# A change to a kernel

A Trainium2 kernel in Tile for eight cores. Each change is traced through the code before it is run; then its result is given, and at the end why.

## The inputs

From the reference program:

~~~python
D_MODEL = 4096
BATCH = 1
SEQ = 256
DEPTH = 1
CHUNK = 64
WINDOW = 128
WIN_CHUNKS = WINDOW // CHUNK
ATTN_HEAD_DIM = 128
ATTN_Q_HEADS = D_MODEL // 256
ATTN_KV_HEADS = ATTN_Q_HEADS // 4
ATTN_WIDTH = ATTN_Q_HEADS * ATTN_HEAD_DIM
KV_WIDTH = ATTN_KV_HEADS * ATTN_HEAD_DIM
HGRN_HEADS = D_MODEL // 256
HGRN_EXPAND = 128
HGRN_HEAD_V = 128
HGRN_WIDTH = HGRN_HEADS * HGRN_EXPAND
HGRN_V_WIDTH = HGRN_HEADS * HGRN_HEAD_V
SPLITS = (ATTN_WIDTH, KV_WIDTH, KV_WIDTH, ATTN_WIDTH,
          HGRN_WIDTH, HGRN_WIDTH, HGRN_V_WIDTH, HGRN_V_WIDTH,
          D_MODEL, D_MODEL)
N_IN = int(sum(SPLITS))
SPLIT_POINTS = tuple(int(p) for p in np.cumsum(SPLITS)[:-1])
EPS = 1e-6
kernel_name = "hybrid_swa_sink_hgrn2_gated_merge"
_drawn_inputs = setup_float32
def setup_float32(seed: int = 0) -> dict:
    key = jax.random.key(0)
    ks = jax.random.split(key, 10)
    f32 = jnp.float32
    x = jax.random.normal(ks[0], (BATCH, SEQ, D_MODEL), f32)
    norm_gain = 1.0 + 0.02 * jax.random.normal(ks[1], (DEPTH, D_MODEL), f32)
    w_in = jax.random.normal(ks[2], (DEPTH, D_MODEL, N_IN), f32) * D_MODEL ** -0.5
    attn_sinks = 0.5 * jax.random.normal(ks[3], (DEPTH, ATTN_Q_HEADS), f32)
    lb_logits = jax.random.normal(ks[4], (DEPTH + 1, HGRN_WIDTH), f32)
    hgrn_norm_gain = 1.0 + 0.02 * jax.random.normal(ks[5], (DEPTH, HGRN_V_WIDTH), f32)
    w_up_attn = jax.random.normal(ks[6], (DEPTH, ATTN_WIDTH, D_MODEL), f32) * ATTN_WIDTH ** -0.5
    w_up_hgrn = jax.random.normal(ks[7], (DEPTH, HGRN_V_WIDTH, D_MODEL), f32) * HGRN_V_WIDTH ** -0.5
    w_out = jax.random.normal(ks[8], (DEPTH, D_MODEL, D_MODEL), f32) * D_MODEL ** -0.5
    final_norm_gain = 1.0 + 0.02 * jax.random.normal(ks[9], (D_MODEL,), f32)
    return {"x": x, "norm_gain": norm_gain, "w_in": w_in, "attn_sinks": attn_sinks,
            "lb_logits": lb_logits, "hgrn_norm_gain": hgrn_norm_gain,
            "w_up_attn": w_up_attn, "w_up_hgrn": w_up_hgrn, "w_out": w_out,
            "final_norm_gain": final_norm_gain}
def setup_float32(seed=0):
    import zlib
    import numpy as np
    out = dict(_drawn_inputs(seed))
    spreads = {}
    factors = {'norm_gain': 5.871, 'attn_sinks': 8.0, 'hgrn_norm_gain': 8.0, 'final_norm_gain': 2.81}
    for name, (base, spread) in spreads.items():
        noise = np.random.default_rng([zlib.crc32(name.encode()), seed]).standard_normal(out[name].shape)
        drawn = base * np.exp(spread * noise) if base else spread * noise
        out[name] = __import__('jax').numpy.asarray(drawn.astype(out[name].dtype))
    for name, factor in factors.items():
        out[name] = (out[name] * factor).astype(out[name].dtype)
    return out
def setup_inputs():
    return {k: jnp.asarray(v).astype(jnp.bfloat16) for k, v in setup_float32(0).items()}
~~~

## The kernel

This version passes the check below.

~~~python
import numpy as np
import concourse.bass as bass
from concourse import mybir
from concourse.masks import make_identity
from concourse.libnrt import PhysicalAddress, get_dma_mask_from_physical, logical_to_physical_core_id
BF = mybir.dt.bfloat16
F32 = mybir.dt.float32
U8 = mybir.dt.uint8
ALU = mybir.AluOpType
ACT = mybir.ActivationFunctionType
AX = mybir.AxisListType
C8 = ("core_a", "core_b", "hbm")
EPS = 1e-6
SCALE = 128 ** -0.5
LEVELS = [64, 32, 16, 8, 4, 2, 1]
def input_shard_spec():
    return {
        "x": (None, None, C8),
        "norm_gain": (None, C8),
        "w_out": (None, None, C8),
        "final_norm_gain": (C8,),
        "attn_sinks": (None, C8),
        "lb_logits": (None, C8),
        "hgrn_norm_gain": (None, C8),
        "w_up_attn": (None, None, C8),
        "w_up_hgrn": (None, None, C8),
    }
def _level_masks():
    s = np.arange(128)[:, None]
    t = np.arange(128)[None, :]
    m = np.zeros((128, len(LEVELS) + 2, 64), np.uint8)
    for i, h in enumerate(LEVELS):
        right = (np.arange(128) // h) % 2 == 1
        m[:, i] = ((s // (2 * h) == t // (2 * h)) & ((s // h) % 2 == 0))[:, right]
    m[:, len(LEVELS):] = np.eye(128, dtype=np.uint8).reshape(128, 2, 64)
    return m
def kernel(tc, ins, outs):
    nc = tc.nc
    ET = mybir.EngineType
    SP, VE, SE, TE, PL = ET.SP, ET.DVE, ET.Activation, ET.PE, ET.Pool
    V, S, P, PE, SY = nc.vector, nc.scalar, nc.gpsimd, nc.tensor, nc.sync
    x = ins["x"][0]
    w_in = ins["w_in"][0]
    out = outs[0][0]
    pidv = V.partition_id()
    masks_d = nc.inline_tensor(_level_masks(), name="masks_d")
    G8 = [list(range(8))]
    with (
        tc.sbuf_pool(name="cst", bufs=1) as c,
        tc.sbuf_pool(name="strm", bufs=6) as strm,
        tc.sbuf_pool(name="tmp", bufs=2) as tmp,
        tc.psum_pool(name="pj", bufs=3) as pj,
        tc.psum_pool(name="sm", bufs=3) as smp,
        tc.psum_pool(name="po", bufs=2) as po,
    ):
        ev_kv = c.tile([128, 8, 256], BF, name="ev_kv")
        ev_a = c.tile([128, 8, 512], BF, tag="ev_a", name="ev_a")
        ev_b = c.tile([128, 8, 512], BF, tag="ev_b", name="ev_b")
        ev_y = [c.tile([128, 8, 256], BF, name=f"ev_y{j}") for j in range(4)]
        ev_o = [c.tile([128, 8, n + 2], BF, name=f"ev_o{t}") for t, n in enumerate((512, 262, 262))]
        ev_xa = c.tile([128, 2, 8, 256], BF, tag="ev_xa", name="ev_xa")
        ev_xb = c.tile([128, 8 * 514], BF, tag="ev_xb", name="ev_xb")
        ev_x = [ev_xa[:, 0], ev_xa[:, 1], ev_xb[:, 0:2048].rearrange("p (r n) -> p r n", r=8), ev_xb[:, 2048:4112].rearrange("p (r n) -> p r n", r=8)]
        shared = [ev_xa[:], ev_xb[:]] + [ev_kv[:], ev_a[:], ev_b[:]] + [e[:] for e in ev_y] + [e[:] for e in ev_o]
        ones_b = c.tile([128, 128], BF, name="ones_b")
        V.memset(ones_b[:], 1.0)
        prm = c.tile([4, 128], BF, name="prm")
        prm2 = c.tile([6, 128], BF, name="prm2")
        identb = c.tile([128, 128], BF, name="identb")
        xr = c.tile([128, 2, 512], BF, name="xr")
        xv = x.rearrange("(t p) d -> p t d", p=128)
        make_identity(nc, identb[:])
        wf = [strm.tile([128, 16, 256], BF, tag="w", name=f"wf{i}") for i in range(2)]
        wq = [strm.tile([128, 16, 256], BF, tag="w", name=f"wqb{i}") for i in range(2)]
        wi = [strm.tile([128, 16, 256], BF, tag="w", name=f"wi{i}") for i in range(2)]
        w_in_j = w_in.rearrange("(r j p) n -> j p r n", j=4, p=128)
        def hload(eng, pid, w, col, j, rs=((0, 4), (4, 8))):
            for r, re in rs:
                k = 8 * (j % 2)
                eng.dma_start(out=w[j // 2][:, k + r:k + re, :], in_=w_in_j[j][:, r:re, bass.ds(pid * 256 + col, 256)])
        def xt(k):
            return ev_x[k % 4][:, k // 4, 0:256]
        xres = c.tile([128, 2, 256], BF, name="xres")
        def wload_in(col, ncols, k0, nk, name, parts=1):
            t = strm.tile([128, nk, ncols], BF, tag="w", name=name)
            n = nk // parts
            for i in range(parts):
                k1 = k0 + n * i
                SY.dma_start(out=t[:, n * i:n * i + n, :], in_=w_in[128 * k1:128 * (k1 + n), bass.ds(col, ncols)].rearrange("(k p) n -> p k n", p=128))
            return t
        ones_f = c.tile([128, 128], F32, name="ones_f")
        P.memset(ones_f[:], 1.0)
        epsc = c.tile([128, 2], F32, name="epsc")
        P.memset(epsc[:, 0:1], EPS)
        P.memset(epsc[:, 1:2], 128 * EPS)
        warm = c.tile([128, 2], F32, name="warm")
        S.activation(warm[:], epsc[:], ACT.Sqrt)
        AT = c.tile([128, 4, 128], BF, name="AT")
        P.memset(AT[:], 0.0)
        vmix = c.tile([128, 2, 128], BF, name="vmix")
        P.memset(vmix[:], 0.0)
        masks = c.tile([128, len(LEVELS) + 2, 64], U8, name="masks")
        sinkb = c.tile([128, 2], BF, name="sinkb")
        gainT = c.tile([128, 4], F32, name="gainT")
        mine = [c.tile([128, 258 if j == 3 else 256], BF, name=f"mine{j}") for j in range(4)]
        fps = [po.tile([128, 256], F32, tag="o", name=f"fps{h}") for h in range(2)]
        qps = [pj.tile([128, 256], F32, tag="p", name=f"qps{h}") for h in range(2)]
        def load_gain():
            prm_ps = smp.tile([128, 4], BF, tag="s", name="prm_ps")
            PE.transpose(prm_ps[:], prm[:], identb[0:4, 0:4])
            V.tensor_copy(gainT[:], prm_ps[:])
        prmT = c.tile([128, 6], F32, name="prmT")
        def load_prm2():
            prm2_ps = smp.tile([128, 6], BF, tag="s", name="prm2_ps")
            PE.transpose(prm2_ps[:], prm2[:], identb[0:6, 0:6])
            V.tensor_copy(prmT[:], prm2_ps[:])
        RB = c.tile([128, 256], F32, name="RB")
        RBh = c.tile([128, 256], F32, name="RBh")
        def make_rb():
            rb_ps = smp.tile([128, 256], F32, tag="s", name="rb_ps")
            for i in range(2):
                PE.matmul(rb_ps[:], ones_b[:], dg[:, i, :, :].rearrange("p t n -> p (t n)"), start=i == 0, stop=i == 1)
            V.tensor_scalar(RBh[:], rb_ps[:], 0.5, None, ALU.mult)
            V.tensor_copy(RB[:], rb_ps[:])
        def proj_w(w0, w1, col, hooks={}):
            ps = pj.tile([128, 256], F32, tag="p", name="pj_ps")
            for k in range(32):
                if k in hooks:
                    hooks[k]()
                wt, kk = (w0, k) if w1 is None else ((w0, k) if k < 16 else (w1, k - 16))
                PE.matmul(ps[:], wt[:, kk, col:col + 128], xt(k), start=k == 0, stop=k == 31)
            return ps
        def wpair(col, name, parts=1):
            return [wload_in(col, 256, 0, 16, name + "0", parts), wload_in(col, 256, 16, 16, name + "1", parts)]
        with tc.collective(replica_groups=G8, shared_outs=shared, sems=16) as cc:
            def bcast(dst, src, i):
                n = cc.remote_dma_broadcast_einops(dst, src, remote_sem=cc.sems[i], repeat="R p f -> S p R f")
                cc.wait_inc(cc.sems[i], n, acquire=[dst])
            fg = tmp.tile([128, 2, 256], F32, tag="f2", name="fg", bufs=4)
            kb = c.tile([128, 2, 256], BF, name="kb")
            def f_evac():
                make_rb()
                ft = tmp.tile([128, 2, 256], F32, tag="f2", name="ft", bufs=4)
                for h in range(2):
                    V.tensor_tensor(ft[:, h, :], fps[h][:], RBh[:], ALU.mult)
                    S.activation(ft[:, h, :], ft[:, h, :], ACT.Tanh)
                    V.tensor_scalar(fg[:, h, :], ft[:, h, :], lc1[:, h:h + 1], lc2[:, h:h + 1], ALU.mult, ALU.add)
                    V.tensor_scalar(kb[:, h, :], fg[:, h, :], -1.0, 1.0, ALU.mult, ALU.add)
            def silu_evac(ps, z, r, h):
                V.tensor_tensor(z[:, h, :], ps[:], RBh[:], ALU.mult)
                th = tmp.tile([128, 256], F32, tag="th", name="th")
                S.activation(th[:], z[:, h, :], ACT.Tanh)
                V.scalar_tensor_tensor(r[:, h, :], th[:], 1.0, z[:, h, :], ALU.add, ALU.mult)
            def silu(col, name, dt, parts=1, hooks=({}, {})):
                w = wpair(col, "w" + name, parts)
                r = c.tile([128, 2, 256], dt, name="r" + name)
                z = tmp.tile([128, 2, 256], F32, tag="f2", name="z" + name, bufs=4)
                for h in range(2):
                    silu_evac(proj_w(w[0], w[1], 128 * h, hooks[h]), z, r, h)
                return r
            def x_piece(j):
                V.tensor_scalar(mine[j][:, 0:256], x_ps[j > 0][:, j, :], gainT[:, j:j + 1], None, ALU.mult)
                bcast(ev_x[j], mine[j][:], 12 + j)
            def head_mm(w, pss, j):
                for r4 in (0, 4):
                    for h in range(2):
                        for r in range(r4, r4 + 4):
                            PE.matmul(pss[h][:], w[j // 2][:, 8 * (j % 2) + r, 128 * h:128 * h + 128], ev_x[j][:, r, 0:256], start=j == 0 and r == 0, stop=j == 3 and r == 7)
            def wi_mm(j):
                for r4 in (0, 4):
                    for t in range(2):
                        for r in range(r4, r4 + 4):
                            PE.matmul(vps[t][:], ev_x[j][:, r, 128 * t:128 * t + 128], wi[j // 2][:, 8 * (j % 2) + r, :], start=j == 0 and r == 0, stop=j == 3 and r == 7)
            warm_ps = pj.tile([128, 128], F32, tag="p", name="warm_ps")
            def warm_up(n):
                for i in range(n):
                    PE.matmul(warm_ps[:], ones_b[:], ones_b[:], start=True, stop=True)
            with tc.manual_schedule(engines={TE, VE, SE, SP}):
                SY.dma_start(out=xr[:, :, 0:128], in_=xv[:, :, 0:128])
                SY.dma_start(out=prm[:], in_=ins["norm_gain"][0].rearrange("(k p) -> k p", p=128))
                SY.dma_start(out=xr[:, :, 128:512], in_=xv[:, :, 128:512])
                pida = S.partition_id()
                hload(S, pida, wf, 7168, 0)
                pid = SY.partition_id()
                S.dma_start(out=prm2[0:4, :], in_=ins["lb_logits"][:, :].rearrange("l (h p) -> (l h) p", p=128))
                S.dma_start(out=prm2[4:6, :], in_=ins["hgrn_norm_gain"][0].rearrange("(h p) -> h p", p=128))
                warm_up(18)
                load_gain()
                x_ps = [smp.tile([128, 4, 256], BF, tag="s", name=f"x_ps{i}") for i in range(2)]
                for j in range(4):
                    if j == 1:
                        warm_up(6)
                    for t in range(2):
                        PE.transpose(x_ps[j > 0][:, j, 128 * t:128 * t + 128], xr[:, t, 128 * j:128 * j + 128], identb[:])
                x_piece(0)
                with nc.allow_low_precision(reason="the sum is kept in fp32 and rounded once when it is written"):
                    for t in range(2):
                        jk = tmp.tile([128, 512], BF, tag="jk", name="jk", bufs=1)
                        S.activation(jk[:], xr[:, t, :], ACT.Square, accum_out=mine[3][:, 256 + t:257 + t])
                V.tensor_copy(wq[0][:, 0, 0:1], mine[0][:, 0:1])
                hload(SY, pid, wq, 5120, 0)
                V.tensor_copy(wf[0][:, 8, 0:1], mine[0][:, 0:1])
                hload(SY, pid, wf, 7168, 1, ((0, 4),))
                hload(SY, pid, wi, 9216, 0)
                warm_up(24)
                vps = [pj.tile([128, 256], F32, tag="p", name="vps0"), smp.tile([128, 256], F32, tag="s", name="vps1")]
                for j in range(4):
                    if j < 3:
                        V.tensor_copy(wf[(j + 1) // 2][:, 8 * ((j + 1) % 2) + 4, 0:1], ev_x[j][:, 0, 0:1])
                        x_piece(j + 1)
                        hload(SY, pid, wf, 7168, j + 1, ((4, 8),))
                        hload(SY, pid, wq, 5120, j + 1)
                        hload(SY, pid, wi, 9216, j + 1)
                        if j < 2:
                            hload(SY, pid, wf, 7168, j + 2, ((0, 4),))
                    if j == 1:
                        SY.dma_start(out=masks[:], in_=masks_d[:, :, :])
                        SY.dma_start(out=sinkb[:], in_=ins["attn_sinks"][:, :].to_broadcast([128, 2]))
                    if j == 2:
                        load_prm2()
                    head_mm(wf, fps, j)
                    if j < 3:
                        head_mm(wq, qps, j)
                        wi_mm(j)
                ss = c.tile([128, 2], F32, name="ss")
                V.tensor_reduce(ss[:], ev_x[3][:, :, 256:258].rearrange("p r t -> p t r"), AX.X, ALU.add)
                rs = c.tile([128, 2], F32, name="rs")
                S.activation(rs[:], ss[:], ACT.Sqrt, bias=epsc[:, 0:1], scale=1.0 / 4096)
                V.reciprocal(rs[:], rs[:])
                dg = c.tile([128, 2, 2, 128], BF, name="dg")
                for t in range(2):
                    V.tensor_scalar(dg[:, 0, t, :], identb[:], rs[:, t:t + 1], None, ALU.mult)
                    V.scalar_tensor_tensor(dg[:, 1, t, :], identb[:], rs[:, t:t + 1], dg[:, 0, t, :], ALU.mult, ALU.subtract)
                hg = c.tile([128, 2], F32, name="hg")
                V.tensor_scalar(hg[:], prmT[:, 4:6], 128.0 ** 0.5, None, ALU.mult)
                lb = c.tile([128, 2], F32, name="lb")
                V.tensor_tensor(lb[:], prmT[:, 2:4], prmT[:, 0:2], ALU.subtract)
                S.activation(lb[:], lb[:], ACT.Exp)
                V.tensor_scalar(lb[:], lb[:], 1.0, None, ALU.add)
                V.reciprocal(lb[:], lb[:])
                V.tensor_scalar(lb[:], lb[:], 2.0 ** -63, None, ALU.max)
                lc1 = c.tile([128, 2], F32, name="lc1")
                V.tensor_scalar(lc1[:], lb[:], -0.5, 0.5, ALU.mult, ALU.add)
                lc2 = c.tile([128, 2], F32, name="lc2")
                V.tensor_tensor(lc2[:], lb[:], lc1[:], ALU.add)
            with tc.manual_schedule(engines={TE, SP}):
                f_evac()
                head_mm(wq, qps, 3)
                wi_mm(3)
                qb = c.tile([128, 2, 256], BF, name="rqb")
                zq = tmp.tile([128, 2, 256], F32, tag="f2", name="zqb", bufs=4)
                for h in range(2):
                    silu_evac(qps[h], zq, qb, h)
                gl = tmp.tile([128, 2, 256], F32, tag="f2", name="gl", bufs=4)
                S.activation(gl[:], fg[:], ACT.Ln)
                Gc = c.tile([128, 2, 256], F32, name="Gc")
                for h in range(2):
                    V.tensor_tensor_scan(Gc[:, h, :], ones_f[:, 0:1].to_broadcast([128, 256]), gl[:, h, :], 0.0, ALU.mult, ALU.add)
                Vh = c.tile([128, 2, 256], BF, name="Vh")
                for t in range(2):
                    V.tensor_scalar(Vh[:, t, :], vps[t][:], rs[:, t:t + 1], None, ALU.mult)
                Gf = Gc[:].rearrange("p h t -> p (h t)")
                kf_ = kb[:].rearrange("p h t -> p (h t)")
                qf_ = qb[:].rearrange("p h t -> p (h t)")
                AXc = c.tile([128, 2, 128], BF, name="AXc")
                osq = c.tile([128, 2, 256], BF, name="osq")
                oun = c.tile([128, 2, 256], F32, name="oun")
                def level(li):
                    h = ([128] + LEVELS + [0])[li]
                    if h:
                        nb = 512 // (2 * h)
                        Gv = Gf.rearrange("p (b u) -> p b u", u=2 * h)
                        D = tmp.tile([128, nb, 2 * h], F32, tag="D", name="D")
                        V.tensor_tensor(D[:], Gv, Gv[:, :, h - 1:h].to_broadcast([128, nb, 2 * h]), ALU.subtract)
                        E = tmp.tile([128, nb, 2 * h], BF, tag="E", name="E")
                        S.activation(E[:, :, h:], D[:, :, h:], ACT.Exp)
                        S.activation(E[:, :, :h], D[:, :, :h], ACT.Exp, scale=-1.0)
                        T = tmp.tile([128, nb, 2 * h], BF, tag="T", name="T", bufs=3)
                        V.tensor_tensor(T[:, :, h:], E[:, :, h:], qf_.rearrange("p (b u) -> p b u", u=2 * h)[:, :, h:], ALU.mult)
                        V.tensor_tensor(T[:, :, :h], E[:, :, :h], kf_.rearrange("p (b u) -> p b u", u=2 * h)[:, :, :h], ALU.mult)
                        L = R = T[:].rearrange("p b u -> p (b u)")
                    else:
                        L, R = kf_, qf_
                    if h == 128:
                        aps = smp.tile([128, 2, 128], F32, tag="s", name="ax_ps")
                        for hd in range(2):
                            PE.matmul(aps[:, hd, :], L[:, 256 * hd:256 * hd + 128], R[:, 256 * hd + 128:256 * hd + 256], start=True, stop=True)
                        V.tensor_copy(AXc[:], aps[:])
                    elif h:
                        nbi = 64 // h
                        aps = smp.tile([128, 4, nbi, h], F32, tag="s", name="al_ps")
                        for i in range(4):
                            PE.matmul(aps[:, i], L[:, 128 * i:128 * i + 128], T[:, nbi * i:nbi * i + nbi, h:], start=True, stop=True)
                        mk = masks[:, li - 1, :].rearrange("p (b u) -> p b u", u=h).unsqueeze(1).to_broadcast([128, 4, nbi, h])
                        V.copy_predicated(AT[:].rearrange("p i (b u) -> p i b u", u=2 * h)[:, :, :, h:], mk, aps[:])
                    else:
                        aps = smp.tile([128, 4, 128], F32, tag="s", name="al_ps")
                        for i in range(4):
                            PE.matmul(aps[:, i, :], L[:, 128 * i:128 * i + 128], R[:, 128 * i:128 * i + 128], start=True, stop=True)
                        mk = masks[:, len(LEVELS):, :].rearrange("p a b -> p (a b)").unsqueeze(1).to_broadcast([128, 4, 128])
                        V.copy_predicated(AT[:], mk, aps[:])
                def h_out():
                    o_ps = smp.tile([128, 2, 256], F32, tag="s", name="o_ps")
                    for hd in range(2):
                        hs = slice(128 * hd, 128 * hd + 128)
                        PE.matmul(o_ps[:, hd, 0:128], Vh[:, 0, hs], AT[:, 2 * hd, :], start=True, stop=True)
                        PE.matmul(o_ps[:, hd, 128:256], Vh[:, 1, hs], AT[:, 2 * hd + 1, :], start=True, stop=False)
                        PE.matmul(o_ps[:, hd, 128:256], Vh[:, 0, hs], AXc[:, hd, :], start=False, stop=True)
                    S.activation(osq[:], o_ps[:], ACT.Square)
                    V.tensor_copy(oun[:], o_ps[:])
                def h_norm():
                    n_ps = smp.tile([128, 512], F32, tag="s", name="n_ps")
                    PE.matmul(n_ps[:], ones_b[:], osq[:].rearrange("p h t -> p (h t)"), start=True, stop=True)
                    rn = tmp.tile([128, 2, 256], F32, tag="f2", name="rn", bufs=4)
                    S.activation(rn[:].rearrange("p h t -> p (h t)"), n_ps[:], ACT.Ln, bias=epsc[:, 1:2])
                    S.activation(rn[:], rn[:], ACT.Exp, scale=-0.5)
                    V.tensor_tensor(oun[:], oun[:], rn[:], ALU.mult)
                w = wpair(pid * 256, "wq", 4)
                qa = c.tile([128, 2, 256], BF, name="qa")
                for h in range(2):
                    ps = proj_w(w[0], w[1], 128 * h, ({}, {8: lambda: level(0), 19: lambda: level(1), 30: lambda: level(2)})[h])
                    V.tensor_tensor(qa[:, h, :], ps[:], RB[:], ALU.mult)
                wkv = wload_in(pid % 2 * 512 + pid // 2 * 128 + 2048, 128, 0, 32, "wkv", 2)
                kvm = c.tile([128, 256], BF, name="kvm")
                ps = proj_w(wkv, None, 0, {9: lambda: level(3), 20: lambda: level(4), 31: lambda: level(5)})
                V.tensor_tensor(kvm[:], ps[:], RB[:], ALU.mult)
                bcast(ev_kv[:], kvm[:], 0)
                vt = c.tile([128, 2, 128], BF, name="vt")
                prb = c.tile([128, 4, 128], BF, name="prb")
                pT = c.tile([128, 4, 128], BF, name="pT")
                oa = c.tile([128, 2, 256], F32, name="oa")
                def att1():
                    kv = c.tile([128, 2, 256], BF, name="kv")
                    V.tensor_copy(kv[:], ev_kv[:, bass.ds(pidv // 2 * 2, 2), :])
                    v_ps = smp.tile([128, 2, 128], BF, tag="s", name="v_ps")
                    for t in range(2):
                        PE.transpose(v_ps[:, t, :], kv[:, 1, 128 * t:128 * t + 128], identb[:])
                    V.tensor_copy(vt[:], v_ps[:])
                    V.tensor_copy(vmix[0:64, :, :], v_ps[0:64, :, :])
                    V.tensor_copy(vmix[64:128, 1, :], v_ps[64:128, 0, :])
                    s_ps = smp.tile([128, 4, 128], F32, tag="s", name="s_ps")
                    for hd in range(2):
                        for t in range(2):
                            PE.matmul(s_ps[:, 2 * hd + t, :], qa[:, hd, 128 * t:128 * t + 128], kv[:, 0, 128 * t:128 * t + 128], start=True, stop=True)
                    for hd in range(2):
                        PE.matmul(s_ps[0:64, 2 * hd + 1, 64:128], qa[:, hd, 128:192], kv[:, 0, 64:128], start=True, stop=True)
                    for hd in range(2):
                        V.memset(s_ps[0:64, 2 * hd, 64:128], -1e30)
                    mx = c.tile([128, 4], F32, name="mx")
                    V.tensor_reduce(mx[:], s_ps[:], AX.X, ALU.max)
                    sk = sinkb[:].unsqueeze(2).to_broadcast([128, 2, 2])
                    nm = c.tile([128, 4], F32, name="nm")
                    V.scalar_tensor_tensor(nm[:].rearrange("p (h t) -> p h t", h=2), mx[:].rearrange("p (h t) -> p h t", h=2), SCALE, sk, ALU.mult, ALU.max)
                    V.tensor_scalar(nm[:], nm[:], -1.0, None, ALU.mult)
                    pr = tmp.tile([128, 4, 128], F32, tag="f2", name="pr", bufs=4)
                    den = c.tile([128, 4], F32, name="den")
                    for i in range(4):
                        S.activation(pr[:, i, :], s_ps[:, i, :], ACT.Exp, bias=nm[:, i:i + 1], scale=SCALE, accum_out=den[:, i:i + 1])
                    es = c.tile([128, 4], F32, name="es")
                    V.tensor_tensor(es[:].rearrange("p (h t) -> p h t", h=2), sk, nm[:].rearrange("p (h t) -> p h t", h=2), ALU.add)
                    S.activation(es[:], es[:], ACT.Exp)
                    V.tensor_tensor(den[:], den[:], es[:], ALU.add)
                    V.reciprocal(den[:], den[:])
                    V.tensor_tensor(prb[:], pr[:], den[:].unsqueeze(2).to_broadcast([128, 4, 128]), ALU.mult)
                def att2():
                    pT_ps = smp.tile([128, 4, 128], BF, tag="s", name="pT_ps")
                    for i in range(4):
                        PE.transpose(pT_ps[:, i, :], prb[:, i, :], identb[:])
                    V.tensor_copy(pT[:], pT_ps[:])
                def att3():
                    oa_ps = smp.tile([128, 2, 256], F32, tag="s", name="oa_ps")
                    for hd in range(2):
                        for t in range(2):
                            PE.matmul(oa_ps[:, hd, 128 * t:128 * t + 64], vmix[:, t, :], pT[:, 2 * hd + t, 0:64], start=True, stop=True)
                            PE.matmul(oa_ps[:, hd, 128 * t + 64:128 * t + 128], vt[:, t, :], pT[:, 2 * hd + t, 64:128], start=True, stop=True)
                    V.tensor_copy(oa[:], oa_ps[:])
                za = silu(pid * 256 + 3072, "za", F32, 1, ({10: lambda: level(6), 21: lambda: level(7)}, {0: lambda: level(8), 14: h_out}))
                zb = silu(pid * 256 + 11264, "zb", F32, 1, ({4: h_norm}, {}))
                aT = c.tile([128, 512], BF, name="aT")
                def attn_done():
                    att3()
                    V.tensor_tensor(aT[:].rearrange("p (h t) -> p h t", h=2), oa[:], za[:], ALU.mult)
                    bcast(ev_a[:], aT[:], 1)
                bT = c.tile([128, 512], BF, name="bT")
                for hd in range(2):
                    V.scalar_tensor_tensor(bT[:, 256 * hd:256 * hd + 256], zb[:, hd, :], hg[:, hd:hd + 1], oun[:, hd, :], ALU.mult, ALU.mult)
                bcast(ev_b[:], bT[:], 2)
                tg = [c.tile([128, 4, 256], F32, name=f"tg{i}") for i in range(2)]
                for i, base in enumerate((13312, 17408)):
                    for q in range(2):
                        w = wpair(pid * 512 + (base + 256 * q), f"wg{i}{q}")
                        for h in range(2):
                            ps = proj_w(w[0], w[1], 128 * h, {(0, 0): {4: att1}, (0, 1): {20: att2}, (1, 0): {8: attn_done}}.get((q, h), {}) if i == 0 else {})
                            V.tensor_tensor(tg[i][:, 2 * q + h, :], ps[:], RBh[:], ALU.mult)
                            S.activation(tg[i][:, 2 * q + h, :], tg[i][:, 2 * q + h, :], ACT.Tanh)
            if True:
                fgain = c.tile([128, 2, 256], BF, name="fgain")
                V.tensor_copy(fgain[:, 0, 0:1], tg[0][:, 1, 0:1])
                V.tensor_copy(xres[:, 0, 0:1], tg[0][:, 1, 0:1])
                SY.dma_start(out=fgain[:], in_=ins["final_norm_gain"][:].rearrange("(o h n) -> o h n", o=1, h=2).to_broadcast([128, 2, 256]))
                SY.dma_start(out=xres[:], in_=xv[:, 0, :].rearrange("p (h n) -> p h n", h=2))
                xr2 = c.tile([128, 2, 256], BF, name="xr2")
                V.tensor_copy(xr2[:, 0, 0:1], tg[0][:, 1, 0:1])
                fgh = c.tile([128, 256], BF, name="fgh")
                for h in range(2):
                    SY.dma_start(out=xr2[64 * h:64 * h + 64, :, :], in_=x[128:256, 256 * h:256 * h + 256].rearrange("(i t) n -> t i n", i=2))
                    V.tensor_scalar(fgh[64 * h:64 * h + 64, :], fgain[64 * h:64 * h + 64, h, :], 0.5, None, ALU.mult)
                V.tensor_scalar(xr2[:], xr2[:], 2.0, None, ALU.mult)
                pair = c.tile([128, 128], BF, name="pair")
                for h in range(2):
                    V.tensor_tensor(pair[:, 64 * h:64 * h + 64], identb[:, 0:64], identb[:, 64:128], ALU.add)
                wup = []
                wua = c.tile([128, 2, 8, 512], BF, tag="xr", name="wua")
                for q in range(2):
                    V.tensor_copy(wua[:, q, 0, 0:1], bT[:, 0:1])
                for i, nme in enumerate(("w_up_attn", "w_up_hgrn")):
                    for q in range(2):
                        t = wua[:, q] if i == 0 else strm.tile([128, 8, 512], BF, tag="w", name=f"wup{i}{q}")
                        SY.dma_start(out=t if i == 0 else t[:], in_=ins[nme][0][1024 * q:1024 * q + 1024, :].rearrange("(k p) n -> p k n", p=128))
                        wup.append(t)
                wo = []
                wov = ins["w_out"][0].rearrange("(r j p) n -> j p r n", j=4, p=128)
                for j in range(4):
                    t = c.tile([128, 8, 512], BF, tag="ev_x" + "ab"[j - 2], name=f"wo{j}") if j >= 2 else strm.tile([128, 8, 512], BF, tag="w", name=f"wo{j}")
                    if j < 3:
                        SY.dma_start(out=t[:], in_=wov[j])
                    wo.append(t)
            for j in range(4):
                pab = []
                for i, ev in enumerate((ev_a, ev_b)):
                    ps = pj.tile([128, 256], F32, tag="p", name="up_ps")
                    for k in range(16):
                        PE.matmul(ps[:], wup[2 * i + k // 8][:, k % 8, 128 * j:128 * j + 128], ev[:, k // 2, 256 * (k % 2):256 * (k % 2) + 256], start=k == 0, stop=k == 15)
                    pab.append(ps)
                t1 = tmp.tile([128, 256], F32, tag="t1", name="t1")
                V.scalar_tensor_tensor(t1[:], tg[0][:, j, :], 1.0, pab[0][:], ALU.add, ALU.mult)
                t2 = tmp.tile([128, 256], F32, tag="t2", name="t2")
                V.scalar_tensor_tensor(t2[:], tg[1][:, j, :], 1.0, pab[1][:], ALU.add, ALU.mult)
                ym = c.tile([128, 256], BF, name=f"ym{j}")
                V.tensor_tensor(ym[:], t1[:], t2[:], ALU.add)
                bcast(ev_y[j][:], ym[:], 3 + j)
                if j == 1:
                    V.tensor_copy(wo[3][:, 0, 0:1], ym[:, 0:1])
                    SY.dma_start(out=wo[3][:], in_=wov[3])
            S.activation(warm[:], tg[1][:, 3, 0:2], ACT.Sqrt, bias=epsc[:, 0:1], scale=0.0)
            def to_rank0(*sends):
                for arm in tc.SwitchCoreId([PL]):
                    me = arm.logical % 8
                    first = arm.logical - me
                    phys = [logical_to_physical_core_id(first + r, arm.node_id_4) for r in range(8)]
                    routes = [get_dma_mask_from_physical(p, phys[0]) for p in phys]
                    root = PhysicalAddress.from_phys(phys[0], node_id=arm.node_id_4)
                    for dst, i, c0, c1 in sends:
                        if me:
                            P.memset(dst[:, 1:, c0:c1], 0.0)
                    for dst, i, c0, c1 in sends:
                        if me:
                            cc.remote_dma(dst[:, me, c0:c1], dst[:, 0, c0:c1], remote_sem=cc.sems[i], pid=root.pnc, routing_id=root.rid, dma_engine_mask=routes[me])
                        else:
                            cc.wait_inc(cc.sems[i], sum(bin(m).count("1") for m in routes[1:]), acquire=[dst[:, 1:, c0:c1]])
            for t in (1, 2):
                P.memset(ev_o[t][:, 0, 0:4], 0.0)
                P.memset(ev_o[t][:, 0, 260:264], 0.0)
            st = c.tile([128, 3], F32, name="st")
            ops = {}
            def out_part(i, c0, cn, js):
                if i not in ops:
                    ops[i] = po.tile([128, cn], F32, tag="o", name=f"out_ps{i}")
                for j in js:
                    for r in range(8):
                        PE.matmul(ops[i][:], ev_y[j][:, r, 0:128], wo[j][:, r, c0:c0 + cn], start=j == 0 and r == 0, stop=j == 3 and r == 7)
            def out_full(i):
                c0 = 256 * i
                xn = c.tile([128, 256], F32, name=f"xn{i}")
                V.scalar_tensor_tensor(xn[:], ops[i][:], 0.5, xres[:, i, :], ALU.mult, ALU.add)
                jk = tmp.tile([128, 256], BF, tag="jk", name="jk3", bufs=1)
                with nc.allow_low_precision(reason="the sum is kept in fp32 and rounded once when it is written"):
                    S.activation(jk[:], xn[:], ACT.Square, accum_out=ev_o[0][:, 0, 512 + i:513 + i])
                V.tensor_tensor(ev_o[0][:, 0, c0:c0 + 256], xn[:], fgain[:, i, :], ALU.mult)
                to_rank0((ev_o[0], 7 + i, c0, c0 + 256 + 2 * i))
            def out_half(i, t, c0, cn):
                ps = po.tile([128, cn], F32, tag="o", name=f"out_ps{i}")
                fused = i == 4
                if fused:
                    for h in range(2):
                        PE.matmul(ps[64 * h:64 * h + 64, :], identb[:, 64 * h:64 * h + 64], xr2[:, t - 1, c0:c0 + cn], start=True, stop=False)
                for j in range(4):
                    for r in range(8):
                        for h in range(2):
                            PE.matmul(ps[64 * h:64 * h + 64, :], ev_y[j][:, r, 64 + 64 * t:128 + 64 * t], wo[j][:, r, 256 * h + c0:256 * h + c0 + cn], start=not fused and j == 0 and r == 0, stop=j == 3 and r == 7)
                src = ps
                if not fused:
                    src = c.tile([128, cn], F32, name=f"xn{i}")
                    V.tensor_tensor(src[:], ps[:], xr2[:, t - 1, c0:c0 + cn], ALU.add)
                q = 260 if c0 else 3
                jk = tmp.tile([128, cn], BF, tag="jk", name="jk3", bufs=1)
                with nc.allow_low_precision(reason="the sum is kept in fp32 and rounded once when it is written"):
                    S.activation(jk[:], src[:], ACT.Square, scale=0.5, accum_out=ev_o[t][:, 0, q:q + 1])
                V.tensor_tensor(ev_o[t][:, 0, 4 + c0:4 + c0 + cn], src[:], fgh[:, c0:c0 + cn], ALU.mult)
                return ev_o[t], 7 + i, 4 + c0 if c0 else 0, 264 if c0 else 4 + cn
            def rstd(t, src):
                S.activation(st[:, t:t + 1], src, ACT.Sqrt, bias=epsc[:, 0:1], scale=1.0 / 4096)
                V.reciprocal(st[:, t:t + 1], st[:, t:t + 1])
            def finish0():
                V.tensor_reduce(st[:, 0:1], ev_o[0][:, :, 512:514], AX.XY, ALU.add)
                rstd(0, st[:, 0:1])
                ob = c.tile([128, 2, 8, 256], BF, tag="ev_a", name="ob0")
                for h in range(2):
                    V.tensor_scalar(ob[:, h, :, :], ev_o[0][:, :, 256 * h:256 * h + 256], st[:, 0:1], None, ALU.mult)
                    (S if h else SY).dma_start(out=out[0:128, :].rearrange("p (r h n) -> h p r n", r=8, h=2)[h], in_=ob[:, h, :, :])
            tots = {}
            def total(t, q, start, stop):
                if start:
                    tots[t] = smp.tile([128, 1], F32, tag="s", name=f"tot{t}")
                for r in range(8):
                    PE.matmul(tots[t][:], pair[:], ev_o[t][:, r, q:q + 1], start=start and r == 0, stop=stop and r == 7)
            def finish(t):
                rstd(t, tots[t][:])
                ob = c.tile([128, 8, 256], BF, tag=f"tg{t - 1}", name=f"ob{t}")
                dst = out[64 + 64 * t:128 + 64 * t, :].rearrange("t (r h n) -> h t r n", r=8, h=2)
                V.tensor_scalar(ob[:], ev_o[t][:, :, 4:260], st[:, t:t + 1], None, ALU.mult)
                for h in range(2):
                    (S if h and t == 2 else SY).dma_start(out=dst[h], in_=ob[64 * h:64 * h + 64])
            with tc.manual_schedule(engines={TE, VE, SE, SP}):
                out_part(0, 0, 256, (0, 1, 2))
                out_part(1, 256, 256, (0,))
                out_part(0, 0, 256, (3,))
                out_full(0)
                out_part(1, 256, 256, (1, 2, 3))
                out_full(1)
                finish0()
                to_rank0(out_half(2, 1, 0, 256))
                to_rank0(out_half(3, 2, 0, 192), out_half(4, 2, 192, 64))
                total(1, 3, True, True)
                finish(1)
                landed = c.tile([128, 8], BF, name="landed")
                V.tensor_copy(landed[:], ev_o[2][:, :, 100])
                V.tensor_copy(landed[:], ev_o[2][:, :, 220])
                total(2, 3, True, False)
                total(2, 260, False, True)
                finish(2)
~~~

## The check

Each version is built for the chip and then run in the instruction-level simulator with its race detector on. The run must end, and the outputs must be finite and agree with the reference within bounds. A version can fail by a data race, a semaphore race, a deadlock, NaN or inf, wrong values, a read of memory that it has not written, or a refusal by the build. The simulator fills memory that was never written with NaN and refuses most reads of bytes that still belong to an earlier tile. Tile gives a tile its slot at its first write; tiles of one tag take their slots in the order in which the code first writes them, while other ready work may be reordered; a deadlock over slots is found when the kernel is built.

## Change 1, to the kernel above

~~~diff
--- before.py
+++ after.py
@@ -213,9 +213,6 @@
                         hload(SY, pid, wi, 9216, j + 1)
                         if j < 2:
                             hload(SY, pid, wf, 7168, j + 2, ((0, 4),))
-                    if j == 1:
-                        SY.dma_start(out=masks[:], in_=masks_d[:, :, :])
-                        SY.dma_start(out=sinkb[:], in_=ins["attn_sinks"][:, :].to_broadcast([128, 2]))
                     if j == 2:
                         load_prm2()
                     head_mm(wf, fps, j)
@@ -321,6 +318,8 @@
                     ps = proj_w(w[0], w[1], 128 * h, ({}, {8: lambda: level(0), 19: lambda: level(1), 30: lambda: level(2)})[h])
                     V.tensor_tensor(qa[:, h, :], ps[:], RB[:], ALU.mult)
                 wkv = wload_in(pid % 2 * 512 + pid // 2 * 128 + 2048, 128, 0, 32, "wkv", 2)
+                SY.dma_start(out=masks[:], in_=masks_d[:, :, :])
+                SY.dma_start(out=sinkb[:], in_=ins["attn_sinks"][:, :].to_broadcast([128, 2]))
                 kvm = c.tile([128, 256], BF, name="kvm")
                 ps = proj_w(wkv, None, 0, {9: lambda: level(3), 20: lambda: level(4), 31: lambda: level(5)})
                 V.tensor_tensor(kvm[:], ps[:], RB[:], ALU.mult)
@@ -374,7 +373,7 @@
                             PE.matmul(oa_ps[:, hd, 128 * t:128 * t + 64], vmix[:, t, :], pT[:, 2 * hd + t, 0:64], start=True, stop=True)
                             PE.matmul(oa_ps[:, hd, 128 * t + 64:128 * t + 128], vt[:, t, :], pT[:, 2 * hd + t, 64:128], start=True, stop=True)
                     V.tensor_copy(oa[:], oa_ps[:])
-                za = silu(pid * 256 + 3072, "za", F32, 1, ({10: lambda: level(6), 21: lambda: level(7)}, {0: lambda: level(8), 14: h_out}))
+                za = silu(pid * 256 + 3072, "za", F32, 2, ({10: lambda: level(6), 21: lambda: level(7)}, {0: lambda: level(8), 14: h_out}))
                 zb = silu(pid * 256 + 11264, "zb", F32, 1, ({4: h_norm}, {}))
                 aT = c.tile([128, 512], BF, name="aT")
                 def attn_done():
@@ -439,7 +438,7 @@
                 ym = c.tile([128, 256], BF, name=f"ym{j}")
                 V.tensor_tensor(ym[:], t1[:], t2[:], ALU.add)
                 bcast(ev_y[j][:], ym[:], 3 + j)
-                if j == 1:
+                if j == 2:
                     V.tensor_copy(wo[3][:, 0, 0:1], ym[:, 0:1])
                     SY.dma_start(out=wo[3][:], in_=wov[3])
             S.activation(warm[:], tg[1][:, 3, 0:2], ACT.Sqrt, bias=epsc[:, 0:1], scale=0.0)
~~~

### Trace

1. The hunks in order.
   - Hunk 1 removes the `j == 1` loads of `masks` and `sinkb` from the SP queue in the first block.
   - Hunk 2 adds both loads after the `wkv` load in the second block (`engines={TE, SP}`).
   - Hunk 3 changes `parts` of `za` from 1 to 2, touching the two strm tiles `wza0` and `wza1` of tag `w`.
   - Hunk 4 moves the touch and load of `wo[3]` (tag `ev_xb`) from `j == 1` to `j == 2` of the up-projection loop.

2. Hunk 1, the writers of `masks`. The tile is `c.tile([128, len(LEVELS) + 2, 64], U8, name="masks")`, which is 9 x 64 = 576 bytes a partition in a pool of one buffer. Unlike `AT` and `vmix`, it has no memset. The removed DMA was its only writer, so the writer is now the one in hunk 2. `sinkb` likewise has only its DMA.

3. Where is `masks` first read? It is read in `level(li)`, through `V.copy_predicated(..., mk, aps[:])`.
   - At li = 0, h = ([128] + LEVELS + [0])[0] = 128. The branch copies into `AXc` and uses no mask.
   - At li = 1, h = 64 and nbi = 1, so `mk` comes from `masks[:, 0, :]`.
   - At li = 2, h = 32 and nbi = 2, so it comes from `masks[:, 1, :]`.
   - At li = 8, h = 0, so it takes `masks[:, 7:, :]`.

4. When are those calls made? The hooks are ordinary Python callables that run inside `proj_w` at `hooks[k]()`. The query projection runs `for h in range(2)` with `({}, {8: lambda: level(0), 19: lambda: level(1), 30: lambda: level(2)})[h]`.
   - With h = 0 there are no hooks.
   - With h = 1, k = 8 calls `level(0)`, k = 19 calls `level(1)` and k = 30 calls `level(2)`.

   All three finish tracing before the line `wkv = wload_in(...)`. The new `masks` DMA stands after that line. Levels 3, 4 and 5 run in the next `proj_w(wkv, ...)`, so they come after the DMA in the code.

5. Can dependency tracking move the DMA ahead of the two early reads? Dependencies come from the access history in program order. At `level(1)` that history holds no write of `masks`, so no read-after-write edge can be formed. The later DMA instead becomes a write after a read and must follow the two `copy_predicated` instructions. Reordering of ready work cannot repair this, because the edge points the other way.

6. What do the two reads find? `masks` gets its slot at its first write, and none has happened. `level(1)` therefore names 64 bytes a partition that no instruction has written, and `level(2)` another 64. Whether this is caught at slot allocation or in the simulator is not shown by the printed lines. Either way it is a read of memory never written. If it were let through, the predicate bytes would be arbitrary, and `AT` would take wrong entries in levels 1 and 2.

7. `sinkb` in hunk 2: its first reader is `sk = sinkb[:]...` in `att1`, called at k = 4 of the first gate projection (i = 0, q = 0, h = 0). That is well after the new DMA, so a normal edge covers it. Nothing is wrong there.

8. Hunk 3: `n = nk // parts` gives 16 // 2 = 8, so the pieces cover t[:, 0:8] and t[:, 8:16], from rows 128*k1 with k1 = k0 and k0 + 8. All 16 blocks are written, and the tile's size and tag are unchanged.

9. Hunk 4: could `wo[3]` be read before its load? Its readers are `out_part(0, 0, 256, (3,))` and later calls, all traced after the loop, so j = 2 still precedes them. `ym` exists at that trip, and the VectorE touch is the first write, taking the `ev_xb` slot. The earlier users `ev_xb` and `ev_x[2..3]` were last read by `xt(k)` in the gate projections, traced before. The DMA then overwrites the touched column as an ordered write after write. This closes.

10. Weighing. Hunks 3 and 4 and the `sinkb` move hold. The `masks` move puts the sole write after the reads of `level(1)` and `level(2)`, on every schedule, since tracing order fixes it. Wrong values could only follow if that read were tolerated, so it ranks first. The forecast is a read of never-written memory, met at the `copy_predicated` of `level(1)`.

Verdict before the run: it reads memory that it has not written, or goes out of bounds (chance of passing: 3 in 100).

### Result

The version read memory that it had not written, or went out of bounds.

~~~text
concourse.bass_interp.WorkerFailure: Worker process crashed during simulation: 1 (exit code 1), 2 (exit code 1), 3 (exit code 1), 4 (exit code 1), 5 (exit code 1), 6 (exit code 1), 7 (exit code 1), 8 (exit code 1)
Worker 1 raised RuntimeError: Attempt to read data for sbuf tensor masks_154 (id: 35) accessed memory that's uninitialized
(The other workers' errors are in this exception's `raised`, and on stderr.)
~~~

## Trying a fix

Steps 4 to 6 found this fault: `masks_154` in the message is the tile `masks`, first read by the `copy_predicated` of `level(1)`. A repair can write it before the query projection's hooks; loading it after `wpair` keeps it in the second block, and `sinkb` can stay.

~~~diff
--- before.py
+++ after.py
@@ -314,4 +314,5 @@
                     V.tensor_tensor(oun[:], oun[:], rn[:], ALU.mult)
                 w = wpair(pid * 256, "wq", 4)
+                SY.dma_start(out=masks[:], in_=masks_d[:, :, :])
                 qa = c.tile([128, 2, 256], BF, name="qa")
                 for h in range(2):
@@ -319,5 +320,4 @@
                     V.tensor_tensor(qa[:, h, :], ps[:], RB[:], ALU.mult)
                 wkv = wload_in(pid % 2 * 512 + pid // 2 * 128 + 2048, 128, 0, 32, "wkv", 2)
-                SY.dma_start(out=masks[:], in_=masks_d[:, :, :])
                 SY.dma_start(out=sinkb[:], in_=ins["attn_sinks"][:, :].to_broadcast([128, 2]))
                 kvm = c.tile([128, 256], BF, name="kvm")
~~~

All mask reads now follow the single write, so each gets a read-after-write edge. The DMA sits behind the query weights on SP; their slots are freed by `head_mm` calls of the first block, which need no mask, so no cycle arises. No space is added. What remains is a fault in the `wo[3]` or `za` hunks that the crash hid; the trace found their orders closed, so that risk is small. Chance of passing: 93 in 100.

The patched version passed the check.

The run confirms that the order of load and mask reads now passes the check; the patched version was not run on a chip. The patch cures the fault. It gives up only the place of the `masks` load behind `wkv`; `sinkb` stays where the change put it. The load could also stand just before the `for h in range(2)` loop. The `za` and `wo[3]` hunks passed with it, but no run tested either alone.

## Why change 1 failed

The deciding rule comes from the code, where program order fixes which write a read depends on, and from the message. In the first kernel these reads were protected because the load stood under `if j == 1:` in the earlier block.

A chip could be harmed too: by the code, the predicate would be whatever bytes lay in that SBUF, so `AT` could take wrong entries. Not run on a chip.

The trace in hindsight. The forecast before the first run was right. Step 4 decided it, by placing the hooks at k = 19 and k = 30 before the `wkv` line; step 5 then showed that tracking cannot turn the order round. Step 6 left open whether slot allocation or the simulator would catch the read; the run stopped "during simulation". The patched version keeps the other two edits, the `parts` of 2 and the later load of `wo[3]`, and the later load of `sinkb`, which agrees with steps 7, 8 and 9.

To carry over. When a load is moved later in a Tile kernel, find every reader of its tile, including those called from hooks inside an earlier loop, and check that, in traced order, the bytes each of them reads are still written before it by the write it is meant to see.
